# A change to a kernel

A Trainium2 kernel in Tile. Each change is traced through the code before it is run; then its result is given, and at the end why.

## The inputs

From the reference program:

~~~python
D_MODEL = 2048
BATCH = 1
SEQ = 256
DEPTH = 2
N_EVEN = (DEPTH + 1) // 2
N_ODD = DEPTH // 2
A_HEADS = 8
A_DK = 128
A_DV = 128
A_QK = A_HEADS * A_DK
A_WIDTH = A_HEADS * A_DV
B_HEADS = 8
B_DK = 128
B_DV = 128
B_QK = B_HEADS * B_DK
B_WIDTH = B_HEADS * B_DV
CONV_K = 4
CHUNK = 64
EVEN_IN = 2 * A_QK + 2 * A_WIDTH + 2 * B_QK + 2 * B_WIDTH + 2 * B_HEADS
EVEN_OUT = A_WIDTH + B_WIDTH
C_HEADS = 16
C_GROUPS = 4
C_HPG = C_HEADS // C_GROUPS
C_DK = 128
C_DV = 128
C_Q = C_HEADS * C_DK
C_KV = C_GROUPS * C_DK
CMP_LEN = 32
CMP_STRIDE = 16
SEL_BLOCK = 64
N_SEL = 8
WINDOW = 512
Q_BLOCK = 128
SEL_Q_BLOCK = 64
SEL_FORCE = 1e4
ODD_IN = C_Q + 6 * C_KV + 3 * C_HEADS
ODD_OUT = C_HEADS * C_DV
D_FF = -(-8 * D_MODEL // (3 * 256)) * 256
NORM_EPS = 1e-6
NEG_INF = -1e30
kernel_name = 'hybrid_hgrn2_gdn_nsa_sandwich'
_drawn_inputs = setup_inputs
def setup_inputs(seed: int = 0) -> dict:
    key = jax.random.key(seed)
    ks = jax.random.split(key, 20)
    f32 = jnp.float32
    nrm = lambda k, shape: jax.random.normal(k, shape, f32)
    w = lambda k, shape, fan_in: nrm(k, shape) * fan_in ** -0.5
    dt = jnp.exp(jax.random.uniform(ks[6], (N_EVEN, B_HEADS), f32, np.log(1e-3), np.log(1e-1)))
    return {
        'x': nrm(ks[0], (BATCH, SEQ, D_MODEL)),
        'norm_g': 1.0 + 0.05 * nrm(ks[1], (DEPTH, 4, D_MODEL)),
        'ab_w_in': w(ks[2], (N_EVEN, D_MODEL, EVEN_IN), D_MODEL),
        'hgrn_lb_logits': 0.5 * nrm(ks[3], (N_EVEN, A_QK)),
        'gdn_conv_w': w(ks[4], (N_EVEN, CONV_K, 2 * B_QK + B_WIDTH), CONV_K),
        'gdn_a_log': jnp.log(jax.random.uniform(ks[5], (N_EVEN, B_HEADS), f32, 1.0, 16.0)),
        'gdn_dt_bias': dt + jnp.log(-jnp.expm1(-dt)),
        'hgrn_norm_g': 1.0 + 0.05 * nrm(ks[7], (N_EVEN, A_DV)),
        'gdn_norm_g': 1.0 + 0.05 * nrm(ks[8], (N_EVEN, B_DV)),
        'ab_w_out': w(ks[9], (N_EVEN, EVEN_OUT, D_MODEL), EVEN_OUT),
        'nsa_w_in': w(ks[10], (N_ODD, D_MODEL, ODD_IN), D_MODEL),
        'nsa_cmp_pos': 0.1 * nrm(ks[11], (N_ODD, 2, CMP_LEN, C_DK)),
        'nsa_cmp_w1': w(ks[12], (N_ODD, 2, CMP_LEN * C_DK, C_DK), CMP_LEN * C_DK),
        'nsa_cmp_w2': w(ks[13], (N_ODD, 2, C_DK, C_DK), C_DK),
        'nsa_w_out': w(ks[14], (N_ODD, ODD_OUT, D_MODEL), ODD_OUT),
        'ffn_w_gu': w(ks[15], (DEPTH, D_MODEL, 2 * D_FF), D_MODEL),
        'ffn_w_down': w(ks[16], (DEPTH, D_FF, D_MODEL), D_FF),
    }
def setup_inputs(seed=0):
    import zlib
    import numpy as np
    out = dict(_drawn_inputs(seed))
    spreads = {}
    factors = {}
    for name, (base, spread) in spreads.items():
        noise = np.random.default_rng([zlib.crc32(name.encode()), seed]).standard_normal(out[name].shape)
        drawn = base * np.exp(spread * noise) if base else spread * noise
        out[name] = __import__('jax').numpy.asarray(drawn.astype(out[name].dtype))
    for name, factor in factors.items():
        out[name] = (out[name] * factor).astype(out[name].dtype)
    return out
~~~

## The kernel

This version passes the check below. Parts that the changes do not touch are left out, as marked.

~~~python
import math
from contextlib import ExitStack
import numpy as np
import concourse.bass as bass
import concourse.tile as tile
from concourse import mybir
F32 = mybir.dt.float32
F32R = mybir.dt.float32r
I32 = mybir.dt.int32
U8 = mybir.dt.uint8
AF = mybir.ActivationFunctionType
OP = mybir.AluOpType
PSUM = bass.MemoryType.PSUM
DRAM = bass.MemoryType.DRAM
TABLES = {AF.Exp: "natural_log_exp_and_others", AF.Ln: "natural_log_exp_and_others",
          AF.Silu: "silu_and_others", AF.Sigmoid: "sigmoid_and_others"}
P = 128
T = 256
NT = T // P
D = 2048
DT = D // P
H = 8
D_FF = 5632
FT = D_FF // P
F_CUTS = (0, 15, 30, 44)
EPS = 1e-6
KC = 8
GRP = 4
# ... lines 29 to 35 stand in the diff
CH = KC * P
BIG = 1e30
NC_HEADS = 16
G = 4
HPG = 4
CMP_LEN = 32
CMP_STRIDE = 16
NCMP = (T - CMP_LEN) // CMP_STRIDE + 1
QSCALE = P ** -0.5
K0 = [0, 1, 2, 3, 8, 9, 10, 11, 12, 13, 4, 5, 14, 15, 6, 7]
LEVELS = (1, 2, 4, 8, 16, 32, 64)
C_ID, C_ONES, C_UC, C_UP, C_SF = range(5)
N_CONST = 5
B = 32
SMALL = [m for m in LEVELS if m < B]
class Clock:
    def __init__(self):
        self.at = dict(tensor=0.0, scalar=0.0, vector=0.0, gpsimd=0.0, sync=0.0)
        self.seen = {}
        self.chain = None
    @staticmethod
    def latency(a, b):
        if a == b == "tensor":
            return 0.0
        if a == "sync":
# ... lines 61 to 63 left out
    def span(ap):
        row = ap.ap[0][0]
        lo = ap.offset % row
        return lo, lo + 1 + sum((n - 1) * s for s, n in ap.ap[1:])
# ... lines 68 to 80 left out
    def wait(self, t):
# ... lines 82 to 90 left out
class Timed:
# ... lines 92 to 94 left out
    def enter(self, op, a, kw):
        if op == "dma_start":
            x, load = (kw["out"], True) if kw["out"].space != DRAM else (kw["in_"], False)
# ... lines 98 to 102 left out
        aps = list(enumerate(a)) + list(kw.items())
# ... lines 104 to 106 left out
        if self.name == "tensor":
            passes = 2 if op == "transpose" else 1 if kw["rhs"].dtype == F32R else 4
# ... lines 109 to 113 left out
    def __getattr__(self, op):
        f = getattr(self.engine, op)
        def timed(*a, **kw):
            self.enter(op, a, kw)
            return f(*a, **kw)
# ... lines 119 to 126 left out
class Weights:
    def __init__(self, nc, raw_pool, hi_pool, lo_pool):
# ... lines 129 to 131 left out
        self.raw, self.there, self.parts = {}, {}, {}
        self.loaded = self.split = self.used = self.live = self.held = 0
    def add(self, src):
        kn, c = src.shape[1], src.shape[2]
        step = max(1, min(kn, CH // 2 // c, KC // 2))
        for k in range(0, kn, step):
            self.items.append((len(self.loads), k, min(step, kn - k), k + step >= kn))
        self.loads.append(src)
    def _load(self):
        src = self.loads[self.loaded]
        n = src.shape[1] * src.shape[2]
        raw = self.raw_pool.tile([P, CH], F32, name="raw", tag="raw")
        self.nc.sync.dma_start(out=raw[:, :n], in_=src.rearrange("p k c -> p (k c)"))
        self.raw[self.loaded], self.there[self.loaded] = raw, self.nc.clock.at["sync"] + 2.0
        self.loaded += 1
        self.live += 1
    def top_up(self, limit=NRAW):
        while self.loaded < len(self.loads) and self.live < limit:
            self._load()
    def _split(self):
        nc, i = self.nc, self.split
        ld, k, kn, last = self.items[i]
        while self.loaded <= ld:
            self._load()
        c = self.loads[ld].shape[2]
        w = self.raw[ld][:, k * c:(k + kn) * c]
# ... lines 158 to 163 left out
        if last:
            del self.raw[ld]
# ... lines 166 to 168 left out
    def prepare(self, n):
        while self.split < min(self.used + n, len(self.items)) and self.held < NSPLIT:
# ... lines 171 to 174 left out
    def take(self):
        i = self.used
        while self.split <= i:
# ... lines 178 to 186 left out
def trunk(tc, I, out, depth=2, parts=("mix", "ffn")):
    clock = Clock()
    nc = TimedCore(tc.nc, clock)
    with ExitStack() as ctx:
        def pool(name, bufs, **kw):
            return ctx.enter_context(tc.tile_pool(name=name, bufs=bufs, **kw))
# ... lines 193 to 201 left out
        S = {}
        def start(gens, steps):
            gens.append(Chain(clock, steps))
        def advance(gens, n, always=False):
            slack = SLACK if gens is soon else SLACK_Q
            for g in gens[:n]:
                if always:
                    clock.wait(g.ready - slack)
# ... lines 210 to 214 left out
        def flush(*lists):
            for gens in lists:
                while gens:
                    advance(gens, len(gens) if gens is soon else 3, always=True)
        def pause(n):
            for _ in range(n):
                yield
        def later(n, steps):
            yield from pause(n)
            yield from steps
# ... lines 225 to 227 left out
        def grab(tag):
            while held[tag] >= 2:
# ... lines 230 to 233 left out
        def ps_tile():
            while live[0] >= 4:
# ... lines 236 to 238 left out
            if len(freed) > 3:
                clock.wait(freed.pop(0))
# ... lines 241 to 259 left out
        def room(n):
            while True:
# ... lines 262 to 268 left out
        def products(src, xs, done, extra=False):
            kt, m = src.shape[1], src.shape[2]
            KH = KC // 2
            for k0 in range(0, kt, KC):
                W.add(src[:, k0:min(k0 + KC, kt)])
            def run():
                if extra:
                    ps = px([P, 2 * T])
                    spare.add(id(ps))
                else:
                    ps = ps_tile()
                for k0 in range(0, kt, KH):
                    ws = W.take()
                    for i, (wh, wl) in enumerate(ws):
                        k = k0 + i
                        x = xs(k)
                        first, last = k == 0, k == kt - 1
                        if done:
                            nc.tensor.matmul(ps[:m], lhsT=wh, rhs=x, start=first, stop=False)
                            nc.tensor.matmul(ps[:m, T:], lhsT=wl, rhs=x[:, :T], start=False, stop=last)
                        else:
                            for w, xx in ((wh, x[:, :T]), (wh, x[:, T:]), (wl, x[:, :T])):
                                nc.tensor.matmul(ps[:, :T], lhsT=w, rhs=xx, start=first and w is wh and xx.offset == x.offset,
                                                 stop=last and w is wl)
                        if i == len(ws) - 1:
                            W.free()
                            if done or not last:
                                W.prepare(LOOK if done else NSPLIT)
                        tick()
                if done:
                    start(soon, done(ps))
                else:
                    S["last"] = ps
            plan.append(run)
        def group(src, xs, done, lead=1):
            kt = src.shape[1]
            k0, step = 0, CH // (GRP * P)
            while k0 < kt:
                kn = min(step, kt - k0) if W.loads else 1
                W.add(src[:, k0:k0 + kn])
                k0 += kn
            def run():
                pss = []
                for ks in (range(lead), *([k] for k in range(lead, kt))):
                    ws = [(k, xs(k), *W.take()[0]) for k in ks]
                    for j in range(GRP):
                        b = slice(j * P, (j + 1) * P)
                        if j == len(pss):
                            pss.append(ps_tile())
                        for k, x, wh, wl in ws:
                            nc.tensor.matmul(pss[j], lhsT=wh[:, b], rhs=x, start=k == 0, stop=False)
                            nc.tensor.matmul(pss[j][:, T:], lhsT=wl[:, b], rhs=x[:, :T], start=False, stop=k == kt - 1)
                        if lead > 1 and k < lead:
                            tick()
                    for _ in ks:
                        W.free()
                    W.prepare(LOOK)
                    tick()
                for j, ps in enumerate(pss):
                    start(soon, later(2 * j, done[j](ps)))
            plan.append(run)
        def narrow_weights(src, raw, **kw):
            kt, m = src.shape[1], src.shape[2]
            ws = S["nw"] = [S["mx"].tile([P, kt // 2, 2, m], F32R, name="nw", bufs=2, **kw) for _ in range(2)]
            nc.gpsimd.dma_start(out=raw, in_=src)
            def steps():
                yield from pause(8)
                for i, w in enumerate(ws):
                    x = raw[:, i * kt // 2:(i + 1) * kt // 2]
                    nc.gpsimd.tensor_copy(w[:, :, 0], x)
                    yield
                    nc.gpsimd.tensor_sub(w[:, :, 1], x, w[:, :, 0].bitcast(F32))
                    S["split"] = i + 1
                    yield
            S["split"] = 0
            start(queue, steps())
        def products_narrow(kt, m, xs, done):
            def run():
                ps = px([P, 2 * T])
                spare.add(id(ps))
                while S["split"] < len(S["nw"]):
                    advance(queue, 3, always=True)
                for k in range(kt):
                    w = S["nw"][2 * k // kt][:, k % (kt // 2)]
                    nc.tensor.matmul(ps[:2 * m], lhsT=w.rearrange("p a m -> p (a m)"), rhs=xs(k),
                                     start=k == 0, stop=k == kt - 1)
                    W.prepare(LOOK)
                    tick()
                start(soon, done(ps))
            plan.append(run)
        def products_nat(src, xs, done):
            kt, w = src.shape[1], src.shape[2]
            for k0 in range(0, kt, CH // w):
                W.add(src[:, k0:k0 + CH // w])
            step = CH // 2 // w
            def run():
                pss = [ps_tile() for _ in range(NT)]
                for k0 in range(0, kt, step):
                    ws = W.take()
                    for i, (wh, wl) in enumerate(ws):
                        k = k0 + i
                        x = xs(k)
                        for t in range(NT):
# ... lines 372 to 381 left out
        h = big.tile([P, DT, T], F32, name="h")
        ng = cst.tile([P, 8, DT], F32, name="ng")
# ... lines 384 to 386 left out
        def load_inputs():
# ... lines 388 to 392 left out
            nc.sync.dma_start(out=ng, in_=I["ng"])
            for k in range(0, DT, 2):
                nc.sync.dma_start(out=h[:, k:k + 2], in_=I["x"][:, k:k + 2])
                W.top_up(1 + k // 2)
            nc.sync.dma_start(out=cm, in_=I["cm"])
# ... lines 398 to 403 left out
        def act(out, in_, func, **kw):
            use_table(func)
            nc.scalar.activation(out, in_, func, **kw)
# ... lines 407 to 415 left out
        def split(x, src, scale=None):
# ... lines 417 to 425 left out
        def rsqrt(y, src, scale, tag):
# ... lines 427 to 431 left out
            nc.vector.tensor_scalar(v, src, scale, EPS, op0=OP.mult, op1=OP.add)
            nc.vector.scalar_tensor_tensor(t, v, -0.5, y, op0=OP.mult, op1=OP.mult)
            nc.vector.tensor_mul(t, t, y)
            nc.vector.scalar_tensor_tensor(y, t, 1.5, y, op0=OP.add, op1=OP.mult)
        class Sum:
# ... lines 437 to 440 left out
            def add(self, src, eng=nc.gpsimd):
                if self.n == 0:
                    nc.scalar.activation(self.acc, src, AF.Square)
                else:
                    sq = ev.tile([P, T], F32, name="sq", tag="sq")
                    nc.scalar.activation(sq, src, AF.Square)
                    if self.n == DT - 1:
                        self.last = sq
                    else:
                        eng.tensor_add(self.acc, self.acc, sq)
                self.n += 1
# ... lines 452 to 454 left out
                                     start=first and t == 0, stop=not first and t == NT - 1)
            def rows(self, p, rc):
                for t in range(NT):
                    nc.tensor.matmul(p[:, t * P:(t + 1) * P], lhsT=rc[:, t:t + 1].to_broadcast([P, P]), rhs=ident,
                                     start=True, stop=True)
            def rstd(self):
                p = px([P, 2 * T])
                self.columns(p, self.acc, True)
                self.columns(p, self.last, False)
                rc = ev.tile([P, NT], F32, name="rc", tag="rc")
                yield
                rsqrt(rc, p[:, T:T + NT], 1.0 / D, "n")
                yield
                yield
                self.rows(p, rc)
                self.r = rc, p[:, :T]
        class Operand:
            def __init__(self, j):
                self.xs = big.tile([P, DT, 2 * T], F32R, name="xs", tag="xs")
                self.sum, self.n, self.m, self.j, self.r = Sum(), 0, 0, j, None
            def __call__(self, k):
                while self.n < min(k + AHEAD, DT):
                    n = self.n
                    if n == 0:
                        scaled(0)
                        residual(0)
                        self.m = self.a = 1
                    while self.m < min(n + (MA if self.m < 3 else 5), DT):
                        scaled(self.m)
                        self.m += 1
                    split(self.xs[:, n], h[:, n], ng[:, self.j, n:n + 1])
                    if n == 0 and "m" in S:
                        nc.scalar.copy(S["m"][2], S["m"][1])
                    while self.a < min(n + RA, DT):
                        residual(self.a)
                        self.a += 1
                    self.sum.add(h[:, n])
                    self.n += 1
                    if self.n == DT:
                        start(soon, self.rstd())
                        soon[-1].ready = clock.at["gpsimd"]
                return self.xs[:, k]
            def rstd(self):
                yield
                yield from self.sum.rstd()
                rc, p = self.sum.r
                r = ev.tile([P, T], F32, name="rn", tag="rn", bufs=1)
                nc.scalar.copy(r, p)
                self.r = rc, r
        def scaled(k):
            if "m" in S:
                m, p, r = S["m"]
                if k < 3:
                    nc.vector.tensor_mul(m[:, k], m[:, k], p)
                else:
                    nc.gpsimd.tensor_mul(m[:, k], m[:, k], r)
        def residual(k):
            if "m" in S:
                nc.vector.tensor_add(h[:, k], h[:, k], S["m"][0][:, k])
        def X(k):
            return S["x"](k)
        def ready():
            while S["x"].r is None:
                yield
# ... lines 519 to 527 left out
        def end_of_sum(j, first):
            flush(queue, soon)
            s, ps, n = S["ms"], S.pop("last"), DT - 1
# ... lines 531 to 545 left out
            ps_free(ps)
            s.rows(p, rc)
            warm(junk, WARM[2])
            S["m"] = S["mt"], p[:, :T], ev.tile([P, T], F32, name="rn", tag="rn", bufs=1)
        def start_sum():
            S["mt"] = big.tile([P, DT, T], F32, name="m", tag="m")
            S["ms"] = Sum()
        def m_done(n, j, first=True, last=True):
            def steps(ps):
                m = S["mt"][:, n]
                if first:
                    evac(ps, m)
                else:
                    t = ev.tile([P, T], F32, name="t", tag="t", bufs=1)
                    evac(ps, t)
                    nc.gpsimd.tensor_add(m, m, t)
                if last:
                    yield
                    S["ms"].add(m)
                    nc.gpsimd.tensor_scalar(m, m, ng[:, j, n:n + 1], None, op0=OP.mult)
                yield
            return steps
        def out_proj(wide, src, j):
            call(start_sum)
            OS = lambda k: S["os"](k)
            group(wide, OS, [m_done(n, j) for n in range(GRP)], lead=3)
            for n in range(GRP, DT):
                if n < DT - 1:
                    products(src[n], OS, m_done(n, j))
                else:
                    call(use_table, AF.Ln)
                    products(src[n], OS, None)
            call(end_of_sum, j, True)
        def ffn(layer):
            gu, dn = I[f"gu{layer}"], I[f"dn{layer}"]
            A = lambda k: S["act"][:, k]
            def new_act():
                flush(soon)
                S["act"] = S["idle"] = big.tile([P, DT, 2 * T], F32R, name="os", tag="os")
            def gate_done(f):
                def steps(ps):
                    yield from ready()
                    r = row()
                    yield from grab("g")
                    g = S["g", f] = ev.tile([P, T], F32, name="g", tag="g")
                    evac(ps, g, r)
                    yield
                    act(g, g, AF.Silu)
                    yield
                return steps
            def up_done(f, dst):
                def steps(ps):
                    yield from ready()
                    r = row()
                    yield from grab("u")
                    u = ev.tile([P, T], F32, name="u", tag="u")
                    evac(ps, u, r)
                    yield
                    nc.gpsimd.tensor_mul(u, u, S.pop(("g", f)))
                    drop("g")
                    yield
                    split(S["act"][:, dst], u)
                    drop("u")
                    yield
                return steps
            call(new_operand, 4 * layer + 2)
            for c in range(len(F_CUTS) - 1):
                f0, f1 = F_CUTS[c], F_CUTS[c + 1]
                call(new_act)
                f = f0
                if c == 0:
                    group(I[f"gug{layer}"], X, [gate_done(0), up_done(0, 0), gate_done(1), up_done(1, 1)])
                    f = 2
                for f in range(f, f1):
                    products(gu[f], X, gate_done(f), extra=f == 2)
                    products(gu[FT + f], X, up_done(f, f - f0))
                if c == 0:
                    call(start_sum)
                mk_done = lambda n: m_done(n, 4 * layer + 3, c == 0, f1 == FT)
                group(I[f"dng{layer}"][:, f0:f1], A, [mk_done(n) for n in range(GRP)])
                for n in range(GRP, DT):
                    if f1 < FT or n < DT - 1:
                        products(dn[n][:, f0:f1], A, mk_done(n))
                    else:
                        call(use_table, AF.Ln)
                        products(dn[n][:, f0:f1], A, None)
            call(end_of_sum, 4 * layer + 3, False)
        def four(ap):
            return ap[:, None, :].to_broadcast([P, 4, P])
        def head_norm(on, dst, g):
            mx = S["mx"]
            ss = mx.tile([P, 4], F32, name="ss", tag="ss", bufs=2)
            rs = mx.tile([P, 4], F32, name="rs", tag="rs", bufs=2)
            for i in range(4):
                junk = ev.tile([P, T], F32, name="sq", tag="sq")
                nc.scalar.activation(junk[:, :P], on[:, i], AF.Square, accum_out=ss[:, i:i + 1])
            yield
            rsqrt(rs, ss, 1.0 / P, "h")
            yield
            yield
            for i in range(4):
                nc.vector.tensor_scalar(on[:, i], on[:, i], rs[:, i:i + 1], None, op0=OP.mult)
            yield
            yield
            pt = px([P, 4, P])
            for i in range(4):
                nc.tensor.transpose(pt[:, i], on[:, i], ident)
            nc.vector.tensor_scalar(dst, pt.rearrange("p (h t) c -> p h (t c)", t=NT), g, None, op0=OP.mult)
            yield
        def four_b(ap):
            return ap[:, None, :].to_broadcast([P, 4, B])
        DIAGONAL = [slice(b, b + B) for b in range(0, P, B)]
        def blocks(m):
            return [(slice(b, b + m), slice(b + m, b + 2 * m)) for b in range(0, P, 2 * m)]
        def open_pool(name):
            S["mctx"] = ExitStack()
            S["mx"] = S["mctx"].enter_context(tc.tile_pool(name=name, bufs=1))
        def close_pool():
            S.pop("mctx").close()
        def even_mixer():
            w = I["w0"]
            E = {}
            def setup():
                open_pool("mx0")
                new_operand(0)
                mx = S["mx"]
                E["ar"] = big.tile([P, DT, T], F32, name="ar", tag="m")
                os = E["os"] = S["idle"] = big.tile([P, DT, 2 * T], F32R, name="os", tag="os")
                def operand(k):
                    if ("os", K0[k]) not in E:
                        flush(queue, soon)
                    return os[:, K0[k]]
                S["os"] = operand
                E["small"] = small = mx.tile([P, 64], F32, name="small")
                nc.gpsimd.dma_start(out=small[:, 0:16], in_=I["hd"])
                nc.gpsimd.dma_start(out=small[:, 16:18], in_=I["gn"])
                nc.gpsimd.dma_start(out=small[:, 18:26], in_=I["lb"])
                E["cw"] = mx.tile([P, 24, 4], F32, name="cw")
                nc.gpsimd.dma_start(out=E["cw"], in_=I["cw"])
                E["vi"] = mx.tile([P, NT, H * P], F32, name="vi")
                narrow_weights(I["wba"], E["ar"][:, DT - 1].rearrange("p (k m) -> p k m", m=16), tag="oT")
            def view(i):
                return E["ar"][:, 2 * i:2 * i + 2].rearrange("p a (b c) -> p (a b) c", b=2)
            def w2tile(shape):
                return S["mx"].tile(shape, F32, name="w2", tag="w2", bufs=4)
            def scalars(ps):
                mx, small = S["mx"], E["small"]
                yield from ready()
                masks = E["ar"][:, 0, :(len(SMALL) + 1) * B].rearrange("p (a c) -> p a c", c=B).bitcast(I32)
                nc.gpsimd.dma_start(out=masks, in_=I["mk"])
                nc.gpsimd.tensor_copy(mk, masks[:, 1:])
                nc.gpsimd.tensor_copy(idb, masks[:, 0])
                yield from grab("u")
                ba = ev.tile([P, T], F32, name="u", tag="u")
                evac(ps, ba[:32], row(), m=32)
                yield
                E["lb"], E["oml"] = lb, oml = small[:, 26:34], small[:, 34:42]
                e1 = small[:, 42:50]
                nc.vector.tensor_sub(lb, small[:, 18:26], small[:, 18:26])
                act(lb, lb, AF.Exp)
                nc.vector.reciprocal(e1, lb)
                nc.vector.tensor_mul(lb, lb, e1)
                nc.vector.tensor_sub(lb, lb, lb)
                nc.vector.tensor_scalar(oml, lb, -1.0, 1.0, op0=OP.mult, op1=OP.add)
                yield
                yield
                pt = px([P, 4, P])
                for t in range(NT):
# ... lines 714 to 724 left out
                nc.vector.tensor_scalar(beta, beta, 1.0, None, op0=OP.add)
# ... lines 726 to 741 left out
                yield from pause(6)
# ... lines 743 to 755 left out
            def gdn_done(p, hh, j, n):
                def steps(ps):
# ... lines 758 to 761 left out
                    yield from ready()
                    yield from grab("g")
# ... lines 764 to 771 left out
                    for a in range(3):
                        nc.vector.scalar_tensor_tensor(y, z[:, a:a + T], cw[:, c, a:a + 1], y,
                                                       op0=OP.mult, op1=OP.add)
# ... lines 775 to 778 left out
            def gdn_mix(p):
# ... lines 780 to 782 left out
                while E.get("busy") or "scalars" not in E:
# ... lines 784 to 851 left out
                yield from pause(5)
# ... lines 853 to 911 left out
                for hh in range(2):
                    b = 2 * hh + 1
                    nc.vector.scalar_tensor_tensor(vn[:, b], py[:, b - 1], ea[:, 1, heads[hh]:heads[hh] + 1], vn[:, b],
                                                   op0=OP.mult, op1=OP.add)
# ... lines 916 to 930 left out
                for hh in range(2):
                    b = 2 * hh + 1
                    nc.vector.scalar_tensor_tensor(on[:, b], pr[:, b - 1], rq[:, hh, 1:2], on[:, b],
                                                   op0=OP.mult, op1=OP.add)
                yield
                yield from finish(on, H + heads[0], E["small"][:, 17:18], "busy")
# ... lines 937 to 953 left out
            def hgrn_mix(p):
# ... lines 955 to 959 left out
                for hh in range(2):
                    hd = heads[hh]
                    nc.vector.tensor_scalar(f[:, hh], f[:, hh], oml[:, hd:hd + 1], lb[:, hd:hd + 1],
                                            op0=OP.mult, op1=OP.add)
                act(l, f, AF.Ln)
                nc.vector.tensor_scalar(f, f, -1.0, 1.0, op0=OP.mult, op1=OP.add)
# ... lines 966 to 1031 left out
                yield from finish(on, heads[0], E["small"][:, 16:17])
            def finish(on, h0, g, flag=None):
                if h0 < H:
                    o = E["vi"][:, :, h0 * P:(h0 + 2) * P]
                else:
                    o = S["mx"].tile([P, 2, T], F32, name="oT", tag="oT", bufs=2)
                yield from head_norm(on, o, g)
                E[flag] = False
                E["o", h0] = o
            def gate_done(h0, i):
                def steps(ps):
                    if i == 0:
                        while E.get("gs", 0) >= 2:
# ... lines 1045 to 1047 left out
                    while ("gs", h0) not in E:
# ... lines 1049 to 1054 left out
                    while ("o", h0) not in E:
# ... lines 1056 to 1066 left out
            group(I["wg0"], X, [gdn_done(0, hh, j, (40, 32)[j] + hh) for hh in range(2) for j in range(2)])
            products_narrow(DT, 16, X, scalars)
            def gdn_proj(p):
                for hh in range(2):
                    for j, blk in enumerate((40, 32, 48)):
                        n = blk + 2 * p + hh
                        if p > 0 or j == 2:
                            products(w[n], X, gdn_done(p, hh, j, n), extra=p + hh == 0)
            def hgrn_proj(p):
                for hh in range(2):
                    for j, blk in ((1, 8), (0, 0)):
                        products(w[blk + 2 * p + hh], X, hgrn_done(p, hh, j))
            def gates(h0):
                n0 = 24 + h0 if h0 < H else 56 + h0 - H
                for i in range(2):
                    products(w[n0 + i], X, gate_done(h0, i))
            def values(b):
                products_nat(I["wi"][b], X, v_done(b))
            for what in "G0 V0 H0 G1 g8 H1 g0 G2 V1 H2 G3 H3 g10 g2 g12 g4 g14 g6".split():
                dict(G=gdn_proj, V=values, H=hgrn_proj, g=gates)[what[0]](int(what[1:]))
            out_proj(I["wog0"], I["wo0"], 1)
            call(close_pool)
        def odd_mixer():
            w = I["w1"]
            E = {}
            SEG = ((0, 128), (128, 144), (144, 272), (272, 288), (288, 544), (544, 800))
            def setup():
                open_pool("mx1")
                new_operand(4)
                mx = S["mx"]
                ar = big.tile([P, DT, T], F32, name="ar", tag="m")
                E["vs"] = ar[:, 0:8].rearrange("p (a t b) c -> p a t (b c)", a=2, t=NT)
                E["bias"] = ar[:, 8:16].rearrange("p (i b) c -> p i (b c)", i=2)
                tmp = big.tile([P, 2 * DT, T], F32, name="tmp", tag="os")
                E["kc"] = tmp[:, 0:8].rearrange("p (a g) t -> p a g t", a=2)
                E["kp"] = tmp[:, 8:16].rearrange("p (i g) t -> p i g t", i=2)
                E["cw"] = [tmp[:, k:k + 4].rearrange("p a (b c) -> p (a b) c", c=P) for k in range(16, 32, 4)]
                E["ds"] = mx.tile([P, 2, 400], F32, name="ds")
                nc.gpsimd.dma_start(out=E["ds"], in_=I["ds"])
                E["sm"] = mx.tile([P, 1 + 2 * CMP_LEN], F32, name="sm")
                nc.gpsimd.dma_start(out=E["sm"], in_=I["sm"])
                E["w2"] = mx.tile([P, 2, P], F32, name="w2c")
                nc.gpsimd.dma_start(out=E["w2"], in_=I["cw2"])
                E["hid"] = mx.tile([P, 2, G, NCMP], F32, name="hid")
                E["kcmp"] = mx.tile([P, G, 16], F32, name="kcmp")
                E["vcmp"] = mx.tile([16, G, P], F32, name="vcmp")
                E["rq"] = mx.tile([P, T], F32, name="rq")
                E["gt"] = mx.tile([P, NC_HEADS, 6], F32, name="gt")
                nc.gpsimd.memset(E["kcmp"], 0.0)
                E["c", 0] = E["c", 1] = 0
                narrow_weights(I["wgl"], tmp[:, 8:11].rearrange("p a c -> p (a c)").rearrange("p (k m) -> p k m", m=48),
                               tag="pt0")
                start(queue, compress())
            def c_done(a, g):
                def steps(ps):
                    yield from ready()
                    evac(ps, E["kc"][:, a, g], row())
                    E["c", a] = E["c", a] + 1
                return steps
            def load_compress(i):
                nc.gpsimd.dma_start(out=E["cw"][i % 4], in_=I["cw1"][i // 4][:, i % 4 * KC:(i % 4 + 1) * KC])
            def compress():
                sm, hid = E["sm"], E["hid"]
                yield from ready()
                for i in range(4):
                    load_compress(i)
                    yield from pause(8)
                for a in range(2):
                    while E["c", a] < G:
                        yield
                    ph = px([P, 2 * T])
                    hv = ph[:, 0:G * NCMP].rearrange("p (g j) -> p g j", g=G)
                    for half in range(2):
                        c0 = 1 + CMP_LEN * a + 16 * half
                        nc.vector.tensor_add(E["kp"][:, half].rearrange("p g (b s) -> p (g b) s", s=16),
                                             E["kc"][:, a].rearrange("p g (b s) -> p (g b) s", s=16),
                                             sm[:, None, c0:c0 + 16].to_broadcast([P, G * 16, 16]))
                        yield
                    for i in range(4):
# ... lines 1146 to 1156 left out
                    yield from second(a, ph)
            def second(a, ph):
                hid, w2, kcmp, vcmp = E["hid"], E["w2"], E["kcmp"], E["vcmp"]
                if a == 0:
                    kv = ph[:, 64:64 + G * NCMP]
                    nc.tensor.matmul(kv, lhsT=w2[:, 0], rhs=hid[:, 0], start=True, stop=True)
                    nc.vector.tensor_copy(kcmp[:, :, 0:NCMP], kv.rearrange("p (g j) -> p g j", g=G))
                else:
                    pv = px([P, G, P])
                    for g in range(G):
                        nc.tensor.matmul(pv[:NCMP, g], lhsT=hid[:, 1, g], rhs=w2[:, 1], start=True, stop=True)
                    nc.scalar.copy(vcmp[:NCMP], pv[:NCMP])
                yield
            def gl_done(ps):
                gt = E["gt"]
                yield from ready()
                nc.vector.tensor_scalar(E["rq"], row(), QSCALE, None, op0=OP.mult)
                yield from grab("u")
# ... lines 1175 to 1188 left out
                nc.vector.tensor_scalar(gt[:, :, 1], gt[:, :, 1], E["sm"][:, 0:1], None, op0=OP.mult)
# ... lines 1190 to 1198 left out
            def start_heads():
                flush(soon, queue)
                os = E["os"] = S["idle"] = big.tile([P, DT, 2 * T], F32R, name="os", tag="os")
# ... lines 1202 to 1206 left out
            def ks_done(g):
                def steps(ps):
                    kk = E["kk", g] = S["mx"].tile([P, 528], F32, name="kk", tag="kk", bufs=2)
                    yield from grab("u")
# ... lines 1211 to 1235 left out
            def attend(g, pair):
# ... lines 1237 to 1242 left out
                def bias_of(i):
                    b = E["bias"][:, i, 0:800]
                    nc.gpsimd.tensor_scalar(b, E["ds"].rearrange("p a b -> p (a b)"),
# ... lines 1246 to 1255 left out
                def head(i):
                    bias = bias_of(i)
                    yield from after(q[:, i], kk[:, 0:528])
                    yield from room(2)
# ... lines 1260 to 1263 left out
                    for j, (c0, c1) in enumerate(SEG):
                        src = p0[:, c0:c1] if j < 4 else p1[:, c0 - 288:c1 - 288]
                        nc.vector.tensor_tensor_reduce(out=sc[:, c0:c1], in0=src, in1=bias[:, c0:c1], scale=1.0,
                                                       scalar=-3e38, op0=OP.add, op1=OP.max,
# ... lines 1268 to 1282 left out
                    yield from room(2)
                    pa, pb = px([P, 4, P]), px([P, 4, P])
                    for j, c in enumerate((0, 416, 144, 544)):
                        nc.tensor.transpose(pa[:, j], sc[:, c:c + P], ident)
                    for j, c in enumerate((288, 672)):
                        nc.tensor.transpose(pb[:, j], sc[:, c:c + P], ident)
                    for j, c in enumerate((128, 272)):
                        nc.tensor.transpose(pb[:16, 2 + j], sc[:, c:c + 16], ident)
                    nc.scalar.copy(pt0[:, :, i], pa.rearrange("p (a t) c -> p a (t c)", a=2))
                    nc.vector.tensor_copy(pt1[:, :, i], pb[:, 0:2])
                    nc.vector.tensor_copy(ptc[:, i], pb[:16, 2:4].rearrange("p t c -> p (t c)"))
                    yield
                yield from head(0)
                while ("two", g, pair) not in E:
                    yield
                yield from head(1)
                yield from room(1)
                po = px([P, 2, T])
                e = slice(g * P, (g + 1) * P)
                for a in range(2):
                    nc.tensor.matmul(po, lhsT=vs[:, a, 0, e], rhs=pt0[:, a], start=a == 0, stop=False)
                yield
                nc.tensor.matmul(po, lhsT=vcmp[:NCMP, g], rhs=ptc[:NCMP], start=False, stop=False)
                for a in range(2):
                    nc.tensor.matmul(po[:, :, P:], lhsT=vs[:, a, 1, e], rhs=pt1[:, a], start=False, stop=a == 1)
                yield
                split(os[:, h0:h0 + 2], po)
                E["os", h0] = E["os", h0 + 1] = True
            call(setup)
            group(I["wg1"], X, [c_done(0, g) for g in range(G)])
            products_narrow(DT, 48, X, gl_done)
            for g in range(G):
                products(w[20 + g], X, c_done(1, g), extra=g == 0)
            for a in range(2):
                products_nat(I["wv"][a], X, v_done(a))
            call(start_heads)
            for g in range(G):
                products(w[24 + g], X, ks_done(g))
                products(w[32 + g], X, kw_done(g))
                for pair in range(2):
                    for i in range(2):
                        products(w[HPG * g + 2 * pair + i], X, q_done(g, pair, i))
            out_proj(I["wog1"], I["wo1"], 5)
            call(close_pool)
        def write_out():
            m, p, r = S["m"]
            nc.scalar.copy(r, p)
            def some(eng, row, k0, k1):
                eng.tensor_mul(m[:, k0:k1], m[:, k0:k1], row[:, None, :].to_broadcast([P, k1 - k0, T]))
                eng.tensor_add(h[:, k0:k1], h[:, k0:k1], m[:, k0:k1])
                nc.sync.dma_start(out=out[:, k0:k1], in_=h[:, k0:k1])
            for i in range(6):
                some(nc.vector, p, 2 * i, min(2 * i + 2, DT - 5))
                if i < 5:
                    some(nc.gpsimd, r, DT - 5 + i, DT - 4 + i)
        for layer in range(depth):
            if "mix" in parts:
                even_mixer() if layer % 2 == 0 else odd_mixer()
            if "ffn" in parts:
                ffn(layer)
        call(write_out)
# ... lines 1344 to 1378 left out
def layout(x, norm_g, ab_w_in, hgrn_lb_logits, gdn_conv_w, gdn_a_log, gdn_dt_bias, hgrn_norm_g,
# ... lines 1380 to 1382 left out
    a["x"] = np.ascontiguousarray(x[0].T.reshape(DT, P, T).transpose(1, 0, 2))
    a["ng"] = np.ascontiguousarray(norm_g.reshape(8, DT, P).transpose(2, 0, 1))
# ... lines 1385 to 1388 left out
    a["wba"] = _wide(w0[:, 8192:8208], 16)[0]
    a["wg0"] = _wide(np.concatenate([w0[:, c:c + P] for c in (5120, 4096, 5248, 4224)], 1), 512)[0]
    a["wog0"] = np.ascontiguousarray(_wide(ab_w_out[0][:, :GRP * P], GRP * P)[0][:, K0])
# ... lines 1392 to 1399 left out
    a["wgl"] = _wide(w1[:, 5120:5168], 48)[0]
    a["wg1"] = _wide(w1[:, 2048:2560], 512)[0]
    a["wog1"] = _wide(nsa_w_out[0][:, :GRP * P], GRP * P)[0]
    a["wo1"] = _tiles(nsa_w_out[0])
    a["cw1"] = np.ascontiguousarray(nsa_cmp_w1[0].reshape(2, CMP_LEN, P, P).transpose(0, 2, 1, 3))
    a["cw2"] = np.ascontiguousarray(nsa_cmp_w2[0].transpose(1, 0, 2))
    i = np.arange(P)
    a["sm"] = np.ascontiguousarray(np.concatenate(
        [(i >= CMP_LEN - 1).astype(np.float32)[:, None], nsa_cmp_pos[0].transpose(2, 0, 1).reshape(P, 2 * CMP_LEN)], 1))
    a["ds"] = _distances()
    for l in range(2):
        a[f"gu{l}"] = _tiles(ffn_w_gu[l])
        a[f"dn{l}"] = _tiles(ffn_w_down[l])
        a[f"gug{l}"] = _wide(np.concatenate([ffn_w_gu[l][:, c:c + P] for c in (0, D_FF, P, D_FF + P)], 1), GRP * P)[0]
        a[f"dng{l}"] = _wide(ffn_w_down[l][:, :GRP * P], GRP * P)[0]
    return a
def kernel(**inputs):
    import concourse.bacc as bacc
    from concourse.bass_utils import run_bass_kernel_spmd
# ... lines 1419 to 1422 left out
    out = nc.dram_tensor("out_h", (P, DT, T), F32, kind="ExternalOutput").ap()
# ... lines 1424 to 1428 left out
~~~

## The check

Each version is built for the chip and then run in the instruction-level simulator with its race detector on. The run must end, and the outputs must be finite and agree with the reference within bounds. A version can fail by a data race, a semaphore race, a deadlock, NaN or inf, wrong values, a read of memory that it has not written, or a refusal by the build. The simulator fills memory that was never written with NaN and refuses most reads of bytes that still belong to an earlier tile. Tile gives a tile its slot at its first write; tiles of one tag take their slots in the order in which the code first writes them, while other ready work may be reordered; a deadlock over slots is found when the kernel is built.

## Change 1, to the kernel above

~~~diff
--- before.py
+++ after.py
@@ -29,7 +29,7 @@
 NRAW = 4
 NSPLIT = 9
 LOOK = 6
-AHEAD, MA, RA = 2, 2, 2
+AHEAD, MA, RA = 3, 4, 4
 WARM = (1, 4, 10, 6)
 SLACK = 0.0
 SLACK_Q = -0.4
~~~

### Trace

1. The diff has one hunk and one line: `AHEAD, MA, RA = 2, 2, 2` becomes `3, 4, 4`. The printed users are all in `Operand.__call__`. `AHEAD` bounds how far `self.n` runs past `k`, which touches the `xs` columns. `MA` bounds `scaled(self.m)` while `self.m < 3`, which touches columns of `m` and the rows `p` and `r`. `RA` bounds `residual(self.a)`, which touches columns of `h` and `m`. No shape, tag or pool size changes.

2. `AHEAD`. The loop is `while self.n < min(k + AHEAD, DT)`. At k=0 it now runs n=0,1,2 instead of 0,1. At k=7 it reaches n=9, and at k=13 it reaches n=15, so `self.n == DT` and `start(soon, self.rstd())` come one call earlier. Does any column run out of bounds? The `min(..., DT)` stops at 16 columns, and `xs` has `DT`. Is `xs[:, k]` produced before it is returned? The loop ends with n ≥ k+1. This part closes.

3. `RA`. The loop is `while self.a < min(n + RA, DT)`. At n=0, `residual(0)` is explicit, then a=1,2,3 follow. At n=1, a=4; at n=8, a=11; at n=12, a=15; afterwards nothing. The question is whether a residual adds a column of `m` that is not yet scaled. The `scaled` loop stands earlier in the same trip. By step 4 it has reached column 4 at n=0 and column n+4 after that, while residuals reach n+3. Each `h[:, n]` has also had its residual before `split(self.xs[:, n], h[:, n], ...)`, since residual n is emitted in an earlier trip. The order of values holds.

4. `MA`. The bound is `n + (MA if self.m < 3 else 5)`, re-evaluated for every `self.m`.
Old run, n=0: `self.m = 1`, bound 2, `scaled(1)`; then m=2, bound 2, stop. Trip n=1: m=2, bound 3, `scaled(2)`; then m=3, bound 6, so `scaled(3)`, `(4)`, `(5)`.
New run, n=0: m=1, bound 4, `scaled(1)`; m=2, bound 4, `scaled(2)`; m=3, bound 0+5=5, `scaled(3)`; m=4, bound 5, `scaled(4)`; m=5 stops. At n=1, `scaled(5)` follows. The last, `scaled(15)`, falls at n=11.
So columns 3 and 4 moved from trip 1 into trip 0.

5. Which operands do those calls read? `if k < 3` uses `nc.vector.tensor_mul(m[:, k], m[:, k], p)`, with `p` in PSUM, filled by `s.rows(p, rc)` in `end_of_sum`. Otherwise it is `nc.gpsimd.tensor_mul(m[:, k], m[:, k], r)`. GpSimd cannot reach PSUM, as the Trainium skill's PSUM page states, and that is why an SBUF copy `r` exists.

6. Who writes `r`? `end_of_sum` only creates it: `S["m"] = S["mt"], p[:, :T], ev.tile([P, T], F32, name="rn", tag="rn", bufs=1)`. The printed writer on this path is `nc.scalar.copy(S["m"][2], S["m"][1])`, under `if n == 0 and "m" in S`, after the `scaled` loop and after `split` of trip 0. In the old run the first `r` reader was `scaled(3)` in trip 1, behind the copy. In the new run `scaled(3)` and `scaled(4)` are issued in trip 0, ahead of the copy.

7. Could dependency tracking reorder the copy before the multiplies? Dependencies follow the order in which code traces accesses. The multiply comes first, so the later copy becomes a write after a read, and no earlier write feeds the multiply. Tile assigns a slot at first write, so this tile has no written bytes at that read. The single `rn` slot also served `Operand.rstd`, which wrote a different tile of that tag, so those older bytes are no lawful source.

8. When is it reached? For the first operand, `scaled` is guarded by `if "m" in S`; with no earlier printed assignment of `S["m"]`, it does nothing there. After `out_proj(..., 1)` runs `end_of_sum`, `ffn(0)` calls `new_operand(2)`, and its first `X(0)` enters trip 0 with `"m"` set. The fault is on that unconditional path, and again for later operands. `write_out` copies `r` first and is unaffected.

9. Weighing: `AHEAD` and `RA` are harmless in the printed lines. `MA` makes GpSimd read the `rn` tile before anything writes it, on every schedule. Stale numbers or a build-time complaint are conceivable forms, but a read of unwritten or foreign bytes names the fault directly. The forecast is failure by such a read.

Verdict before the run: it reads memory that it has not written, or goes out of bounds (chance of passing: 3 in 100).

### Result

The version read memory that it had not written, or went out of bounds.

~~~text
RuntimeError: Attempt to read data for sbuf tensor rn_7376 (id: 1142) accessed memory that's potentially conflicting with
  - rn_485 (line 501, 
~~~

## Trying a fix

Steps 6 and 7 found it: `rn_7376` is the tile from `end_of_sum`, read by `scaled(3)` before its copy; `rn_485` (line 501) is likely `Operand.rstd`'s. The message is cut. Moving the copy ahead of the `scaled` loop supplies `r` and keeps all three new values.

~~~diff
--- before.py
+++ after.py
@@ -480,10 +480,10 @@
                         residual(0)
                         self.m = self.a = 1
+                        if "m" in S:
+                            nc.scalar.copy(S["m"][2], S["m"][1])
                     while self.m < min(n + (MA if self.m < 3 else 5), DT):
                         scaled(self.m)
                         self.m += 1
                     split(self.xs[:, n], h[:, n], ng[:, self.j, n:n + 1])
-                    if n == 0 and "m" in S:
-                        nc.scalar.copy(S["m"][2], S["m"][1])
                     while self.a < min(n + RA, DT):
                         residual(self.a)
~~~

The copy now writes the whole `rn` tile before `scaled(3)` and `scaled(4)` are traced, so both wait for it. No tile, slot or PSUM space is added. ScalarE and VectorE both read `p`, but Tile serializes such accesses to one bank. The remaining risk is that the shifted clock changes the emission order of chains, or that a left-out line depends on the copy's old place. Both look small. Chance of passing: 90 in 100.

The patched version passed the check.

The pass confirms that the copy of `p` into `r`, traced before the `scaled` loop, removes the refused read, with all three constants kept. The patch cures the fault. It gives up the copy's place behind column 0's `split` and behind `scaled(1)` and `scaled(2)`. Those two multiplies now follow a copy that reads the same PSUM row `p`. The patched version was not run on a chip.

## Why change 1 failed

The deciding rule comes from the check: a tile gets its slot at its first write, and most reads of bytes that still belong to an earlier tile are refused.

Before the change, an `MA` of 2 stopped trip 0 at column 2, so `self.m` did not reach 3 ahead of the copy. By the code a chip would be harmed too: the multiplies would use bytes other than this sum's `r` (not run).

The trace in hindsight. Step 6 decided it, resting on the bounds in step 4. Recounted, those bounds hold, as do those of steps 2 and 3. Step 4's closing sentence leaves out column 2, which also moved from trip 1 into trip 0; it reads `p`, so the fault does not turn on it.

Step 3 is false in a detail: "since residual n is emitted in an earlier trip". `residual(0)` is emitted in trip 0 itself, ahead of the `split`; the order it defends still holds.

The first result settles step 9's doubt about the form: a refused read of another tile's bytes. Counted back from the marked line 519, line 501 is the `rn` tile in `Operand.rstd`, the one step 7 pointed to. Step 8's claim about the first operand relies on no left-out line assigning `S["m"]`. The patched version passed with `AHEAD` at 3 and `RA` at 4, which agrees with steps 2 and 3 but tests neither separately.

To carry over. When a lookahead constant changes, rerun the first trip of each loop it bounds, including any second bound it unlocks, and check that every tile read there has been written earlier in the code.
